# A change to a kernel

A Trainium2 kernel in Tile. Each change is traced through the code before it is run; then its result is given, and at the end why.

## The inputs

From the reference program:

~~~python
D_MODEL = 1024
BATCH = 1
SEQ = 256
DEPTH = 1
N_MEM = 256
EPS = 1e-6
FOX_HEADS = 8
FOX_HEAD_DIM = 64
FOX_WIDTH = FOX_HEADS * FOX_HEAD_DIM
Q_BLOCK = 128
GDN_HEADS = 4
GDN_HEAD_DIM = 128
GDN_WIDTH = GDN_HEADS * GDN_HEAD_DIM
CONV_WIDTH = 4
CHUNK = 64
MIX_WIDTH = FOX_WIDTH + GDN_WIDTH
IN_PROJ_SIZES = (FOX_WIDTH, FOX_WIDTH, FOX_WIDTH, FOX_HEADS,
                 GDN_WIDTH, GDN_WIDTH, GDN_WIDTH, GDN_WIDTH, GDN_HEADS, GDN_HEADS)
IN_PROJ_WIDTH = sum(IN_PROJ_SIZES)
SPLIT_POINTS = tuple(np.cumsum(IN_PROJ_SIZES)[:-1].tolist())
MEM_HEADS = 4
MEM_HEAD_DIM = D_MODEL // MEM_HEADS
D_FF = 2816
FFN_RESIDUAL_WEIGHT = 0.5
CONV_WIDTH_2 = D_MODEL
CONV_TAPS = 31
DIFF_HEADS = 8
DIFF_HEAD_DIM = 64
DIFF_V_DIM = 2 * DIFF_HEAD_DIM
QK_WIDTH = DIFF_HEADS * 2 * DIFF_HEAD_DIM
ATTN_WIDTH = DIFF_HEADS * DIFF_V_DIM
ROPE_THETA = 500000.0
ROPE_DIM = DIFF_HEAD_DIM // 4
IN_SIZES = (CONV_WIDTH_2, CONV_WIDTH_2, QK_WIDTH, QK_WIDTH, ATTN_WIDTH, D_MODEL, D_MODEL)
def setup_inputs(seed=0):
    out = dict(first_inputs(seed))
    for name, value in second_inputs(seed + 1).items():
        if name != "x":
            out[name + "_2"] = value
    return out
def setup_inputs(seed=0):
    import zlib
    import numpy as np
    out = dict(_drawn_inputs(seed))
    spreads = {}
    factors = {'ffn1_post_norm': 3.338,
     'gdn_out_norm': 3.304,
     'mix_post_norm': 2.901,
     'mem_pre_norm': 3.858,
     'mem_kv_norm': 2.733,
     'mem_post_norm': 3.343,
     'ffn2_pre_norm': 4.346,
     'ffn2_post_norm': 6.842,
     'norm1_g_2': 6.874,
     'conv_dw_b_2': 64.0,
     'conv_ln_g_2': 43.695,
     'conv_ln_b_2': 64.0,
     'b_pw2_2': 64.0,
     'q_norm_g_2': 8.0,
     'k_norm_g_2': 8.0,
     'lambda_q1_2': 64.0,
     'lambda_k1_2': 64.0,
     'lambda_q2_2': 8.0,
     'lambda_k2_2': 8.0,
     'subln_g_2': 39.775,
     'norm2_g_2': 6.784,
     'router_bias_2': 8.0}
    for name, (base, spread) in spreads.items():
        noise = np.random.default_rng([zlib.crc32(name.encode()), seed]).standard_normal(out[name].shape)
        drawn = base * np.exp(spread * noise) if base else spread * noise
        out[name] = __import__('jax').numpy.asarray(drawn.astype(out[name].dtype))
    for name, factor in factors.items():
        out[name] = (out[name] * factor).astype(out[name].dtype)
    return out
~~~

## The kernel

This version passes the check below. Parts that the changes do not touch are left out, as marked.

~~~python
import math
from contextlib import ExitStack
import concourse.bass as bass
from concourse import mybir
dt = mybir.dt
F32, F32R, I32 = dt.float32, dt.float32r, dt.int32
AF = mybir.ActivationFunctionType
ALU = mybir.AluOpType
AX = mybir.AxisListType
PSUM = bass.MemoryType.PSUM
P = 128
T = 256
D = 1024
# ... lines 14 to 26 stand in the diff
    import numpy as np
    c = np.zeros((P, CW), np.float32)
    def put(name, v):
        o, w = COFF[name]
        c[: v.shape[0], o : o + w] = v
    r, q = np.arange(P)[:, None], np.arange(P)[None, :]
    tri = r <= q
    same = r // 64 == q // 64
    put("ident", r == q)
    put("tri", tri)
    put("triblk", tri & same)
    put("blk1", same)
    put("gmask", np.where(tri & same, 0.0, NEG))
    put("lvl", np.concatenate(
        [(r // (2 * s) == q // (2 * s)) & (r % (2 * s) < s) & (q % (2 * s) >= s) for s in (1, 2, 4, 8, 16, 32)], 1))
    diag = np.where(r >= q, 0.0, NEG)
    put("fmask", np.concatenate([diag, 0 * diag, diag], 1))
    put("tris", r < q)
    put("iota1", np.broadcast_to(q + 1, (P, P)))
# ... lines 46 to 51 stand in the diff
    return np.power(500000.0, -np.arange(0, 16, 2) / 16.0).astype(np.float32)[None]
class Net:
    def __init__(self, tc, A, es):
# ... lines 55 to 61 stand in the diff
        self.ps = pool("ps", 8, space=PSUM)
        nc = self.nc
        self.ident = self.cst.tile([P, P], F32, name="ident")
        nc.sync.dma_start(self.ident, A["consts"][:, :P])
        self.mhalf = self.cst.tile([P, 64], F32, name="mhalf")
        nc.gpsimd.memset(self.mhalf, -0.5)
        self.ones = self.cst.tile([P, P], F32, name="ones")
        nc.gpsimd.memset(self.ones, 1.0)
        self.h = self.cst.tile([P, 2, D], F32, name="h")
    def c(self, name):
        o, w = COFF[name]
        return self.C[:, o - self.C0 : o - self.C0 + w]
    def load_consts(self, pool, first, last):
        self.C0 = COFF[first][0]
        n = sum(COFF[last]) - self.C0
        self.C = pool.tile([P, n], F32, name="C")
        self.nc.scalar.dma_start(self.C, self.A["consts"][:, self.C0 : self.C0 + n])
    def psum(self, name="ps"):
        return self.ps.tile([P, 512], F32, name=name, tag="ps")
    def rstd(self, ss, n, mean, out=None, mul=1.0):
        nc = self.nc
        w = ss.shape[-1]
        o = out if out is not None else self.act.tile([P, w], F32, name="rs", tag="rs", bufs=4)
        nc.gpsimd.tensor_scalar(o, ss, mean, EPS, ALU.mult, ALU.add)
        nc.gpsimd.tensor_tensor(o, o, self.mhalf[: o.shape[0], :w], ALU.pow)
# ... lines 87 to 89 left out
    def bcast(self, vec, n=D, tag="gB", bufs=2, eng=None):
        t = self.act.tile([P, n], F32, name=tag, tag=tag, bufs=bufs)
        (eng or self.nc.sync).dma_start(t, vec.broadcast_to([P, n]))
        return t
    def split(self, hi, lo, src):
        self.nc.scalar.copy(hi, src)
        self.nc.vector.tensor_sub(lo, src, hi.bitcast(F32))
    def transpose_split(self, src, hi, lo, t):
        nc = self.nc
        n = src.shape[-1] // P
        pt = self.psum("tp")
        for c in range(n):
            nc.tensor.transpose(pt[:, c * P : (c + 1) * P], src[:, c * P : (c + 1) * P], self.ident)
        pv = pt[:, : n * P].rearrange("p (c t) -> p c t", c=n)
        sl = slice(t * P, (t + 1) * P)
        self.split(hi[:, :, sl], lo[:, :, sl], pv)
    def xT(self, tag="xT", bufs=1, kc=8):
        hi = self.act.tile([P, kc, T], F32R, name=tag + "h", tag=tag + "h", bufs=bufs)
        lo = self.act.tile([P, kc, T], F32R, name=tag + "l", tag=tag + "l", bufs=bufs)
        return hi, lo
    def norm_T(self, src, gain, tag="xT"):
# ... lines 111 to 113 left out
        for t in range(2):
            for b in range(2):
                jk = self.act.tile([P, 512], F32, name="junk", tag="junk", bufs=1)
                nc.scalar.activation(jk, src[:, t, b * 512 : b * 512 + 512], AF.Square,
                                     accum_out=ss[:, t, b : b + 1])
        nc.vector.tensor_add(ss[:, :, 0], ss[:, :, 0], ss[:, :, 1])
        rs = self.rstd(ss[:, :, 0], D, 1.0 / D)
        hi, lo = self.xT(tag)
        for t in range(2):
            for b in range(2):
                xn = self.act.tile([P, 512], F32, name="xn", tag="xn", bufs=3)
                s = slice(b * 512, b * 512 + 512)
                nc.vector.scalar_tensor_tensor(xn, src[:, t, s], rs[:, t : t + 1], gB[:, s], ALU.mult, ALU.mult)
                self.transpose_split(xn, hi[:, 4 * b : 4 * b + 4], lo[:, 4 * b : 4 * b + 4], t)
        return hi, lo
    def post_norm(self, fps, gain, mul):
# ... lines 130 to 132 left out
        for t in range(2):
# ... lines 134 to 137 left out
            rs = self.rstd(ss[:, t, 0:1], D, 1.0 / D, mul=mul)
            for b in range(2):
                s = slice(b * 512, b * 512 + 512)
# ... lines 141 to 146 left out
        raw = self.wraw.tile([P, kc, n], F32, name="wraw", tag="wraw")
        nc.sync.dma_start(raw, ap.rearrange("(c p) n -> p c n", p=P))
        return self.wsplit(raw)
    def wsplit(self, raw):
        kc, n = raw.shape[1:]
        out = []
        st = min(kc, max(1, 1024 // n))
        for c in range(0, kc, st):
            hi = self.whi.tile([P, st, n], F32R, name="whi", tag="whi")
            lo = self.wlo.tile([P, st, n], F32R, name="wlo", tag="wlo")
            self.split(hi, lo, raw[:, c : c + st])
            out += [(hi[:, i], lo[:, i]) for i in range(st)]
        return out
# ... lines 160 to 172 left out
    def lin_wide(self, xT, W, last=True):
# ... lines 174 to 176 left out
        ps = [[self.psum("lw") for _ in range(2)] for _ in range(2)]
# ... lines 178 to 193 left out
    def ffn(self, n):
        nc, A = self.nc, self.A
        xT = self.norm_T(self.h, A[n + "_pre_norm"])
        wg, wu, wd = A[n + "_w_gate"][0], A[n + "_w_up"][0], A[n + "_w_down"][0]
        with self.tc.tile_pool(name="ffn", bufs=1) as pool:
            hh = pool.tile([P, DFF // P, T], F32R, name="hh")
            hl = pool.tile([P, DFF // P, T], F32R, name="hl")
# ... lines 201 to 231 left out
        pt = self.psum("tp")
# ... lines 233 to 237 left out
        return self.mp.tile([P, 4, P], F32, name=name, tag="w2", bufs=20)
    def mixer(self):
        nc, A, tc = self.nc, self.A, self.tc
        W = A["w_in"][0]
# ... lines 242 to 253 left out
    def gates(self, xT, W):
        nc, A, mp = self.nc, self.A, self.mp
# ... lines 256 to 260 left out
        wh = mp.tile([P, 8, 32], F32R, name="wsmh")
        wl = mp.tile([P, 8, 32], F32R, name="wsml")
        self.split(wh, wl, w)
        ps = self.psum("gt")
# ... lines 265 to 270 left out
        pt = self.psum("gtT")
# ... lines 272 to 309 left out
        tri, ones = self.c("tri"), self.ones
# ... lines 311 to 332 left out
        return dict(nF=nF, Fq=Fq, gl=gl, gcum=gcum, eg=eg, etail=etail, beta=beta)
    def gdn_inputs(self, xT, W, g):
        nc, A, mp = self.nc, self.A, self.mp
# ... lines 336 to 338 left out
        for gi, nm in enumerate(("k", "q", "v")):
# ... lines 340 to 351 left out
            for t in range(2):
# ... lines 353 to 355 left out
                pv = pt.rearrange("p (h d) -> p h d", h=4)
# ... lines 357 to 410 left out
    def gdn_decay(self, g, t, out):
        nc, mp = self.nc, self.mp
# ... lines 413 to 415 left out
        pg = self.psum("G")
        nc.tensor.matmul(pg, self.ones, gtri.rearrange("p h c -> p (h c)"), start=True, stop=True)
        pv = pg.rearrange("p (h c) -> p h c", h=4)
# ... lines 419 to 427 left out
        nc, mp = self.nc, self.mp
# ... lines 429 to 464 left out
        nc, mp = self.nc, self.mp
# ... lines 466 to 474 left out
        ps = [self.psum("fv") for _ in range(2)]
# ... lines 476 to 480 left out
    def fox(self, qkv, g, mT):
        nc, mp = self.nc, self.mp
        q, k, v = qkv
        fmask = self.c("fmask")
# ... lines 485 to 526 left out
    def gdn(self, g, tk, mT):
        nc, A, mp = self.nc, self.A, self.mp
# ... lines 529 to 531 left out
        S = None
        for t in range(2):
            TT = tk["TT", t]
            pu, pw = self.psum("u"), self.psum("w")
# ... lines 536 to 543 left out
            for hf in range(2):
# ... lines 545 to 548 left out
                else:
                    pv = self.psum("ws")
# ... lines 551 to 571 left out
                S = S2
# ... lines 573 to 583 left out
    def memory(self):
        nc, A, tc = self.nc, self.A, self.tc
        with tc.tile_pool(name="mem", bufs=1) as mp:
# ... lines 587 to 589 left out
            W = A["mem_w_kv"][0]
# ... lines 591 to 608 left out
            for h in range(4):
# ... lines 610 to 614 left out
                p = mp.tile([P, 2, T], F32, name="mp", tag="mp", bufs=2)
                mx = mp.tile([P, 2], F32, name="mmx", tag="mmx", bufs=2)
                sm = mp.tile([P, 2], F32, name="msm", tag="msm", bufs=2)
                pv = ps.rearrange("p (t k) -> p t k", t=2)
# ... lines 619 to 643 left out
        nc, A, tc = self.nc, self.A, self.tc
# ... lines 645 to 655 left out
                    w = self.wraw.tile([P, 2048], F32, name="wraw", tag="wraw")
# ... lines 657 to 675 left out
    def norm_mod_T(self, gain, i):
        nc, A = self.nc, self.A
        g = self.act.tile([8, P], F32, name="rowsT", tag="rowsT", bufs=2)
        nc.scalar.dma_start(g, gain.rearrange("o (c p) -> (o c) p", p=P))
        pt = self.psum("tp")
# ... lines 681 to 684 left out
        sh = self.modc[:, 8 * i : 8 * i + 8]
# ... lines 686 to 693 left out
        hi, lo = self.xT()
# ... lines 695 to 709 left out
    def block(self):
        nc, A, tc = self.nc, self.A, self.tc
        W = A["w_in_2"][0]
# ... lines 713 to 751 left out
        nc, A, mp = self.nc, self.A, self.mp
# ... lines 753 to 776 left out
    def conv_norm(self, y):
        nc, A, mp = self.nc, self.A, self.mp
# ... lines 779 to 786 left out
        pv = self.psum("var")
# ... lines 788 to 800 left out
        hi, lo = self.xT()
# ... lines 802 to 806 left out
    def rope_tables(self):
        nc, A, mp = self.nc, self.A, self.mp
        pi = mp.tile([P, 2], I32, name="posi")
# ... lines 810 to 832 left out
    def diff_proj(self, xT, W):
        nc, A, mp = self.nc, self.A, self.mp
        cs, sn = self.rope_tables()
        out = []
        for nm, c0, g, mul in (("q", 2048, "q_norm_g_2", 0.125), ("k", 3072, "k_norm_g_2", 1.0)):
# ... lines 838 to 841 left out
            for b in range(2):
                ps = [self.psum("dq") for _ in range(2)]
                self.lin_tok(xT, W, c0 + 512 * b, 512, ps)
                for t in range(2):
# ... lines 846 to 863 left out
                    for c in range(4):
                        nc.tensor.transpose(pt[:, c * P : (c + 1) * P],
                                            x[:, 2 * c : 2 * c + 2].rearrange("p g d -> p (g d)"), self.ident)
                    nc.scalar.copy(dT[:, 4 * b : 4 * b + 4, t * P : (t + 1) * P],
                                   pt.rearrange("p (c q) -> p c q", c=4))
            out.append(dT)
        v = mp.tile([P, 2, D], F32, name="dv")
        for b in range(2):
            ps = [self.psum("dv") for _ in range(2)]
            self.lin_tok(xT, W, 4096 + 512 * b, 512, ps)
# ... lines 874 to 876 left out
    def diff_attn(self, at, sg):
        nc, A, mp = self.nc, self.A, self.mp
        qT, kT, v = at
        lam = []
        for i in ("1", "2"):
            a = mp.tile([P, 64], F32, name="la" + i)
            b = mp.tile([P, 64], F32, name="lb" + i)
            nc.scalar.dma_start(a, A["lambda_q%s_2" % i].broadcast_to([P, 64]))
            nc.scalar.dma_start(b, A["lambda_k%s_2" % i].broadcast_to([P, 64]))
            e = mp.tile([P, 1], F32, name="le" + i)
            nc.vector.tensor_mul(a, a, b)
            nc.vector.tensor_reduce(e, a, AX.X, ALU.add)
            nc.scalar.activation(e, e, AF.Exp)
            lam.append(e)
# ... lines 891 to 894 left out
        nc.scalar.dma_start(gB, A["subln_g_2"].broadcast_to([P, P]))
        self.load_consts(mp, "fmask", "fmask")
        fm = self.C
        spans = ((0, 0, P), (1, P, 3 * P))
        for hg in range(2):
            po = [self.psum("do") for _ in range(2)]
            for j in range(4):
                h = hg * 4 + j
                s = mp.tile([P, 2, 3 * P], F32, name="ds", tag="ds", bufs=2)
                mx = mp.tile([P, 2, 2], F32, name="dmx", tag="dmx", bufs=2)
                sm = mp.tile([P, 2, 2], F32, name="dsm", tag="dsm", bufs=2)
                for m in range(2):
                    r = slice(64 * m, 64 * m + 64)
                    pS = self.psum("ds")
# ... lines 909 to 912 left out
                for t, a, e in spans:
                    nc.vector.tensor_reduce(mx[:, t], s[:, :, a:e], AX.X, ALU.max, negate=True)
# ... lines 915 to 925 left out
                for i in range(3):
                    nc.tensor.transpose(pp[:, i * P : (i + 1) * P], s[:, 0, i * P : (i + 1) * P], self.ident)
                aT = mp.tile([P, 3 * P], F32, name="daT", tag="daT", bufs=2)
                nc.scalar.copy(aT, pp[:, : 3 * P])
                vh = lambda t: v[:, t, h * P : (h + 1) * P]
                o = slice(j * P, (j + 1) * P)
# ... lines 932 to 934 left out
            for t in range(2):
# ... lines 936 to 939 left out
                nc.vector.tensor_reduce(ss, v4(jk), AX.X, ALU.add)
                rs = self.rstd(ss, P, 1.0 / P, mul=1.0 - LAMBDA_INIT)
                y = self.act.tile([P, 512], F32, name="xn", tag="xn", bufs=3)
                nc.vector.tensor_mul(v4(y), v4(po[t]), rs.unsqueeze(2).broadcast_to([P, 4, P]))
                nc.vector.tensor_mul(v4(y), v4(y), gB.unsqueeze(1).broadcast_to([P, 4, P]))
                d = sg[:, t, hg * 512 : (hg + 1) * 512]
                nc.vector.tensor_mul(d, d, y)
    def moe(self):
# ... lines 948 to 954 stand in the diff
            acc = self.shared(h2T)
            self.experts(h2t, U, acc)
            gB = self.mod_row(5)
            self.add_gated(acc, gB)
            self.overflow(h2t, U, gB)
    def moe_norm(self):
        nc, A, mp = self.nc, self.A, self.mp
        gB = self.bcast(A["norm2_g_2"])
        sB = self.mod_row(4)
        hB = mp.tile([P, 2048], F32, name="shB", tag="xeh", bufs=LB)[:, :D]
        nc.sync.dma_start(hB, self.modr[24:32, :].rearrange("c p -> (c p)").unsqueeze(0).broadcast_to([P, D]))
# ... lines 966 to 973 left out
        rs = self.rstd(ss[:, :, 0], D, 1.0 / D)
        hi, lo = self.xT()
        th = mp.tile([P, 2, D], F32R, name="h2h")
        tl = mp.tile([P, 2, D], F32R, name="h2l")
        for t in range(2):
            for b in range(2):
                s = slice(b * 512, b * 512 + 512)
                xn = self.act.tile([P, 512], F32, name="xn", tag="xn", bufs=3)
                nc.vector.scalar_tensor_tensor(xn, self.h[:, t, s], rs[:, t : t + 1], gB[:, s], ALU.mult, ALU.mult)
                nc.vector.tensor_add(xn, xn, hB[:, s])
                self.transpose_split(xn, hi[:, 4 * b : 4 * b + 4], lo[:, 4 * b : 4 * b + 4], t)
                self.split(th[:, t, s], tl[:, t, s], xn)
        return (hi, lo), (th, tl)
# ... lines 987 to 996 stand in the diff
            nc.tensor.matmul(ps[:64, :T], wh[:, k], xh[:, k], start=k == 0, stop=False)
            nc.tensor.matmul(ps[:64, :T], wh[:, k], xl[:, k], start=False, stop=False)
            nc.tensor.matmul(ps[:64, :T], wl[:, k], xh[:, k], start=False, stop=k == 7)
        lg = mp.tile([64, T], F32, name="lg")
        nc.vector.tensor_copy(lg, ps[:64, :T])
        pt = self.psum("lgT")
        for t in range(2):
            nc.tensor.transpose(pt[:, t * 64 : t * 64 + 64], lg[:, t * P : (t + 1) * P], self.ident[:64, :64])
        mk = lambda n, w=64: mp.tile([P, 2, w], F32, name=n)
        bB = mp.tile([P, 64], F32, name="rbB")
        nc.scalar.dma_start(bB, A["router_bias_2"].broadcast_to([P, 64]))
        sc, ch = mk("scores"), mk("choice")
        nc.scalar.activation(sc, pt[:, : 2 * 64].rearrange("p (t e) -> p t e", t=2), AF.Sigmoid)
        nc.vector.tensor_add(ch, sc, bB.unsqueeze(1).broadcast_to([P, 2, 64]))
# ... lines 1011 to 1014 left out
        gs = mk("gs", 8)
        nc.vector.tensor_add(gs, m8[:, :, :, 0], m8[:, :, :, 1])
        c1 = mp.tile([P, 2, 8, 8], F32, name="rk1")
        c2 = mp.tile([P, 2, 8, 8], F32, name="rk2")
        gj = gs.unsqueeze(2).broadcast_to([P, 2, 8, 8])
        gi = gs.unsqueeze(3).broadcast_to([P, 2, 8, 8])
        nc.vector.tensor_tensor(c1, gj, gi, ALU.is_gt)
        nc.vector.tensor_tensor(c2, gj, gi, ALU.is_equal)
        low = self.c("low8").rearrange("p (i j) -> p i j", i=8).unsqueeze(1).broadcast_to([P, 2, 8, 8])
        nc.vector.tensor_mul(c2, c2, low)
        nc.vector.tensor_add(c1, c1, c2)
        gm = mk("gm", 8)
        nc.vector.tensor_reduce(gm, c1, AX.X, ALU.add)
        nc.vector.tensor_scalar(gm, gm, 3.5, None, ALU.is_lt)
        pen = mk("pen", 8)
        nc.vector.tensor_scalar(pen, gm, -1.0, -NEG, ALU.add, ALU.mult)
        g8 = lambda a: a.rearrange("p t (g e) -> p t g e", g=8)
        b8 = lambda a: a.unsqueeze(3).broadcast_to([P, 2, 8, 8])
        nc.vector.tensor_mul(g8(ch), g8(ch), b8(gm))
        nc.vector.tensor_add(g8(ch), g8(ch), b8(pen))
        v8, mr, sel = mk("v8", 8), mk("mr"), mk("sel")
# ... lines 1036 to 1038 left out
        nc.vector.tensor_tensor(sel, mr, ch, ALU.is_lt)
        gates, den = mk("gates"), mp.tile([P, 2], F32, name="den")
        nc.vector.tensor_mul(gates, sel, sc)
        nc.vector.tensor_reduce(den, gates, AX.X, ALU.add)
        nc.vector.reciprocal(den, den)
        for t in range(2):
            nc.vector.tensor_scalar(gates[:, t], gates[:, t], den[:, t : t + 1], 2.5, ALU.mult, ALU.mult)
        return sel, gates
# ... lines 1047 to 1053 stand in the diff
        nc.tensor.matmul(pp[:, 64:128], tris, sel[:, 1], start=False, stop=True)
        pc = self.psum("cnt")
        for t in range(2):
            nc.tensor.matmul(pc[:E, 0:1], sel[:, t], ones[:, 0:1], start=t == 0, stop=t == 1)
        pm = mp.tile([P, 2, E], F32, name="pm")
        nc.vector.scalar_tensor_tensor(pm, pp[:, 0:128].rearrange("p (t e) -> p t e", t=2), 1.0, sel,
                                       ALU.add, ALU.mult)
        pmT, gT = mp.tile([E, T], F32, name="pmT"), mp.tile([E, T], F32, name="gT")
        pt = self.psum("pmT")
# ... lines 1063 to 1128 stand in the diff
            nc.vector.tensor_mul(s, s, ps[m + 2][:, :T])
            self.split(hh[:, m], hl[:, m], s)
        return self.lin_wide((hh, hl), A["w_sh_down_2"][0], last=False)
# ... lines 1132 to 1144 stand in the diff
            self.xi = 1 - self.xi
            tag = "xTh" if self.xi else "xTl"
            xe = [self.act.tile([P, 8, 256], F32, name="xe", tag=tag, bufs=1)[:, :, :n]]
        for c in range(0, 8, 2):
            ps = self.psum("gx")
            for i in range(2):
                f = slice((c + i) * P, (c + i + 1) * P)
                j = 0
                for t in range(2):
                    for h in (th, tl):
                        nc.tensor.matmul(ps[:, i * n : (i + 1) * n], h[:, t, f], G[:, t], start=j == 0, stop=j == 3)
                        j += 1
            pv = ps[:, : 2 * n].rearrange("p (i s) -> p i s", i=2)
            if L:
                self.split(xe[0][:, c : c + 2], xe[1][:, c : c + 2], pv)
            elif c % 4:
                nc.vector.tensor_copy(xe[0][:, c : c + 2], pv)
            else:
                nc.scalar.copy(xe[0][:, c : c + 2], pv)
# ... lines 1164 to 1177 stand in the diff
                nc.tensor.transpose(pt[:, b * T + t * P : b * T + (t + 1) * P],
                                    G[:, t, b * P : (b + 1) * P].bitcast(F32), self.ident)
# ... lines 1180 to 1223 stand in the diff
        for k in range(0, 8, 2):
            for i, (hi, lo) in enumerate(self.wsplit(w[k // 4][:, k % 4 : k % 4 + 2])):
                c = k + i
# ... lines 1227 to 1324 stand in the diff
                    nc.tensor.matmul(ps, g, yh, start=True, stop=False)
                    nc.tensor.matmul(ps, g, yl, start=False, stop=True)
                    s = slice(b * 512, b * 512 + 512)
# ... lines 1328 to 1333 stand in the diff
        for t in range(2):
            self.nc.sync.dma_start(o[:, t], self.h[:, t])
def _net(tc, A, stages):
    with ExitStack() as es:
        net = Net(tc, A, es)
        net.load_x()
# ... lines 1340 to 1360 left out
norm2_g_2 w_router_2 router_bias_2 w_exp_gu_2 w_exp_down_2 w_sh_gu_2 w_sh_down_2""".split()
_STAGES = ("ffn1", "mix", "mem", "ffn2", "blk", "moe")
def kernel(**inputs):
    import numpy as np
# ... lines 1365 to 1368 left out
    arrays, A = {}, {}
    for name in _NAMES:
        a = np.ascontiguousarray(inputs[name])
        arrays["in_" + name] = a
        A[name] = nc.dram_tensor("in_" + name, a.shape, dt.from_np(a.dtype), kind="ExternalInput").ap()
    for name, a in (("consts", _consts()), ("freqs", _freqs())):
        arrays["in_" + name] = a
        A[name] = nc.dram_tensor("in_" + name, a.shape, F32, kind="ExternalInput").ap()
    A["out"] = nc.dram_tensor("out_0", (1, T, D), F32, kind="ExternalOutput").ap()
# ... lines 1378 to 1381 left out
~~~

## The check

Each version is built for the chip and then run in the instruction-level simulator with its race detector on. The run must end, and the outputs must be finite and agree with the reference within bounds. A version can fail by a data race, a semaphore race, a deadlock, NaN or inf, wrong values, a read of memory that it has not written, or a refusal by the build. The simulator fills memory that was never written with NaN and refuses most reads of bytes that still belong to an earlier tile. Tile gives a tile its slot at its first write; tiles of one tag take their slots in the order in which the code first writes them, while other ready work may be reordered; a deadlock over slots is found when the kernel is built.

## Change 1, to the kernel above

~~~diff
--- before.py
+++ after.py
@@ -14,13 +14,15 @@
 EPS = 1e-6
 DFF = 2816
 NEG = -1e30
-NL, NS = 14, 40
-WX, LB = 0, 1
+NL, NS, NQ = 14, 10, 29
+Q0 = 4 * NL + 2 * (NS + NS % 2)
+NSUB = Q0 + 4 * ((NQ + 3) // 4)
+NRAW, WX, LB = 4, 2, 1
 LAMBDA_INIT = 0.8 - 0.6 * math.exp(0.0)
 TWO_PI = (6.28125, 0.0019350051879882812, 3.0199159819567533e-07)
 COFF, CW = {}, 0
 for _n, _w in (("ident", P), ("tri", P), ("triblk", P), ("blk1", P), ("gmask", P), ("lvl", 6 * P),
-               ("fmask", 3 * P), ("tris", P), ("iota1", P), ("low8", 64), ("ecol", 1)):
+               ("fmask", 3 * P), ("tris", P), ("iota1", P), ("low8", 64), ("ecol", 1), ("sel4", 4)):
     COFF[_n] = (CW, _w)
     CW += _w
 def _consts():
@@ -46,6 +48,7 @@
     i8, j8 = np.arange(64) // 8, np.arange(64) % 8
     put("low8", np.broadcast_to(j8 < i8, (P, 64)))
     put("ecol", np.arange(P)[:, None])
+    put("sel4", r // 32 == np.arange(4)[None])
     return c
 def _freqs():
     import numpy as np
@@ -55,7 +58,7 @@
         self.tc, self.nc, self.A, self.es = tc, tc.nc, A, es
         pool = lambda name, bufs, **k: es.enter_context(tc.tile_pool(name=name, bufs=bufs, **k))
         self.cst = pool("cst", 1)
-        self.wraw = pool("wraw", 6)
+        self.wraw = pool("wraw", NRAW)
         self.whi = pool("whi", 4)
         self.wlo = pool("wlo", 4)
         self.act = pool("act", 1)
@@ -948,7 +951,7 @@
         nc, A, tc = self.nc, self.A, self.tc
         with tc.tile_pool(name="moe", bufs=1) as mp:
             self.mp = mp
-            self.load_consts(mp, "tris", "ecol")
+            self.load_consts(mp, "tris", "sel4")
             h2T, h2t = self.moe_norm()
             sel, gates = self.route(h2T)
             U = self.units(sel, gates)
@@ -987,10 +990,10 @@
     def route(self, h2T):
         nc, A, mp = self.nc, self.A, self.mp
         xh, xl = h2T
-        w = mp.tile([P, 8, 64], F32, name="wr")
+        w = mp.tile([P, 8, 64], F32, name="wr", tag="GT", bufs=4)
         nc.scalar.dma_start(w, A["w_router_2"][0].rearrange("(c p) n -> p c n", p=P))
-        wh = mp.tile([P, 8, 64], F32R, name="wrh")
-        wl = mp.tile([P, 8, 64], F32R, name="wrl")
+        wh = mp.tile([P, 8, 64], F32R, name="wrh", tag="yh", bufs=2)
+        wl = mp.tile([P, 8, 64], F32R, name="wrl", tag="yl", bufs=2)
         self.split(wh, wl, w)
         ps = self.psum("rt")
         for k in range(8):
@@ -1047,7 +1050,7 @@
     def units(self, sel, gates):
         nc, mp = self.nc, self.mp
         tris, ones, jrow = self.c("tris"), self.ones, self.c("iota1")
-        E, NSUB = 64, 2 * NL + NS
+        E = 64
         pp = self.psum("pos")
         nc.tensor.matmul(pp[:, 0:64], tris, sel[:, 0], start=True, stop=True)
         nc.tensor.matmul(pp[:, 64:128], ones, sel[:, 0], start=True, stop=False)
@@ -1063,66 +1066,56 @@
         for t in range(2):
             nc.tensor.transpose(pt[:E, t * P : (t + 1) * P], pm[:, t], self.ident)
             nc.tensor.transpose(pt[:E, T + t * P : T + (t + 1) * P], gates[:, t], self.ident)
-        nc.vector.tensor_copy(pmT, pt[:E, :T])
+        nc.scalar.copy(pmT, pt[:E, :T])
         nc.scalar.copy(gT, pt[:E, T:])
         col = lambda n, w=1: mp.tile([E, w], F32, name=n)
-        c, n, a, rem = col("cnt"), col("nSL", 2), col("na"), col("rem")
+        c, n, rem = col("cnt"), col("nSLQ", 3), col("rem")
+        hS, nL, hQ = n[:, 0:1], n[:, 1:2], n[:, 2:3]
         nc.vector.tensor_copy(c, pc[:E, 0:1])
-        nc.vector.tensor_scalar(a, c, 192.5, None, ALU.is_gt)
-        nc.vector.scalar_tensor_tensor(n[:, 1:2], c, 64.5, a, ALU.is_gt, ALU.add)
-        nc.vector.scalar_tensor_tensor(rem, n[:, 1:2], -128.0, c, ALU.mult, ALU.add)
-        nc.vector.tensor_scalar(n[:, 0:1], rem, 0.5, None, ALU.is_gt)
+        nc.vector.tensor_scalar(nL, c, 192.5, None, ALU.is_gt)
+        nc.vector.scalar_tensor_tensor(nL, c, 64.5, nL, ALU.is_gt, ALU.add)
+        nc.vector.scalar_tensor_tensor(rem, nL, -128.0, c, ALU.mult, ALU.add)
+        nc.vector.tensor_scalar(hS, rem, 32.5, None, ALU.is_gt)
+        nc.vector.scalar_tensor_tensor(hQ, rem, 0.5, hS, ALU.is_gt, ALU.subtract)
         pi = self.psum("idx")
-        nc.tensor.matmul(pi[:E, 0:2], tris[:E, :E], n, start=True, stop=True)
-        nc.tensor.matmul(pi[:E, 2:4], ones[:E, :E], n, start=True, stop=True)
-        ix = col("ix", 4)
-        nc.vector.tensor_copy(ix, pi[:E, 0:4])
+        nc.tensor.matmul(pi[:E, 0:3], tris[:E, :E], n, start=True, stop=True)
+        nc.tensor.matmul(pi[:E, 3:6], ones[:E, :E], n, start=True, stop=True)
+        ix, ix1 = col("ix", 6), col("ix1", 3)
+        nc.vector.tensor_copy(ix, pi[:E, 0:6])
+        nc.vector.tensor_scalar(ix1, pi[:E, 0:3], 1.0, None, ALU.add)
         Sel, Off = col("Sel", NSUB), col("Off", NSUB)
+        nc.gpsimd.memset(Sel, 0.0)
+        nc.gpsimd.memset(Off, 0.0)
         d, g = col("ud", NL), col("ug", NL)
-        ix1 = col("ix1", 2)
-        nc.vector.tensor_scalar(ix1, ix[:, 0:2], 1.0, None, ALU.add)
         nc.vector.tensor_scalar(d, jrow[:E, :NL], ix1[:, 1:2], None, ALU.subtract)
-        nc.vector.tensor_scalar(g, d, n[:, 1:2], None, ALU.is_lt)
+        nc.vector.tensor_scalar(g, d, nL, None, ALU.is_lt)
         nc.vector.scalar_tensor_tensor(g, d, -0.5, g, ALU.is_gt, ALU.mult)
-        nc.vector.scalar_tensor_tensor(d, d, 128.0, g, ALU.mult, ALU.mult)
+        nc.vector.tensor_scalar(d, d, 128.0, None, ALU.mult)
+        for i in range(4):
+            nc.vector.tensor_copy(Sel[:, i : 4 * NL : 4], g)
+            nc.vector.tensor_scalar(Off[:, i : 4 * NL : 4], d, 32.0 * i, None, ALU.add)
+        n128 = col("n128")
+        nc.vector.tensor_scalar(n128, nL, 128.0, None, ALU.mult)
         for i in range(2):
-            nc.vector.tensor_copy(Sel[:, i : 2 * NL : 2], g)
-            nc.vector.scalar_tensor_tensor(Off[:, i : 2 * NL : 2], g, 64.0 * i, d, ALU.mult, ALU.add)
-        n128 = col("n128")
-        nc.vector.tensor_scalar(n128, n[:, 1:2], 128.0, None, ALU.mult)
-        nc.vector.tensor_scalar(Sel[:, 2 * NL :], jrow[:E, :NS], ix1[:, 0:1], n[:, 0:1], ALU.is_equal, ALU.mult)
-        nc.vector.tensor_scalar(Off[:, 2 * NL :], Sel[:, 2 * NL :], n128, None, ALU.mult)
+            o = slice(4 * NL + i, 4 * NL + 2 * NS, 2)
+            nc.vector.tensor_scalar(Sel[:, o], jrow[:E, :NS], ix1[:, 0:1], hS, ALU.is_equal, ALU.mult)
+            nc.vector.tensor_scalar(Off[:, o], Sel[:, o], n128, 32.0 * i, ALU.mult, ALU.add)
+        o = slice(Q0, Q0 + NQ)
+        nc.vector.tensor_scalar(Sel[:, o], jrow[:E, :NQ], ix1[:, 2:3], hQ, ALU.is_equal, ALU.mult)
+        nc.vector.tensor_scalar(Off[:, o], Sel[:, o], n128, None, ALU.mult)
+        nc.vector.tensor_mul(Off, Off, Sel)
         pid = self.psum("ids")
         nc.tensor.matmul(pid[:1, :NSUB], self.c("ecol")[:E], Sel, start=True, stop=True)
         ids = mp.tile([1, NSUB], I32, name="ids")
         nc.vector.tensor_copy(ids, pid[:1, :NSUB])
         Pu, gU = self.unit_cols(pmT, gT, Sel, Off, "s")
         return dict(ids=ids, Pu=Pu, gU=gU, pmT=pmT, gT=gT, n=n, ix=ix)
-    def unit_cols(self, pmT, gT, Sel, Off, tag):
-        nc, mp = self.nc, self.mp
-        E, n = Sel.shape
-        nOff = mp.tile([E, n], F32, name="nOff" + tag)
-        nc.vector.tensor_scalar(nOff, Off, -1.0, None, ALU.mult)
-        pu = self.psum("Pu")
-        pg = self.psum("gU")
-        for t in range(2):
-            s = slice(t * P, (t + 1) * P)
-            o = slice(t * n, (t + 1) * n)
-            nc.tensor.matmul(pu[:, o], pmT[:, s], Sel, start=True, stop=False)
-            nc.tensor.matmul(pu[:, o], self.ones[:E], nOff, start=False, stop=True)
-            nc.tensor.matmul(pg[:, o], gT[:, s], Sel, start=True, stop=True)
-        Pu = mp.tile([P, 2, n], F32, name="Pu" + tag)
-        nc.vector.tensor_copy(Pu, pu[:, : 2 * n].rearrange("p (t u) -> p t u", t=2))
-        gU = mp.tile([P, 2, n, 2], F32R, name="gU" + tag)
-        pv = pg[:, : 2 * n].rearrange("p (t u) -> p t u", t=2)
-        self.split(gU[:, :, :, 0], gU[:, :, :, 1], pv)
-        return Pu, gU
     def shared(self, h2T):
         nc, A, mp = self.nc, self.A, self.mp
         ps = [self.psum("sh") for _ in range(4)]
         self.lin_feat(h2T, A["w_sh_gu_2"][0], 0, ps)
-        hh = mp.tile([P, 2, T], F32R, name="shh")
-        hl = mp.tile([P, 2, T], F32R, name="shl")
+        hh = mp.tile([P, 2, T], F32R, name="shh", tag="yh", bufs=2)
+        hl = mp.tile([P, 2, T], F32R, name="shl", tag="yl", bufs=2)
         for m in range(2):
             s = self.act.tile([P, 512], F32, name="xn", tag="xn", bufs=3)[:, :T]
             nc.scalar.activation(s, ps[m][:, :T], AF.Silu)
@@ -1132,13 +1125,12 @@
     def slots(self, h2t, Pu, gU, u0, nb, L):
         nc, mp = self.nc, self.mp
         th, tl = h2t
-        ns, n = 2 * nb, 128 * nb
+        ns, n = 4 * nb, 128 * nb
         G = mp.tile([P, 2, 256], F32R, name="G", tag="G", bufs=2)[:, :, :n]
         nc.vector.tensor_tensor(
-            G.rearrange("p t (u s) -> p t u s", s=64),
-            self.c("iota1")[:, 0:64].unsqueeze(1).unsqueeze(1).broadcast_to([P, 2, ns, 64]),
-            Pu[:, :, u0 : u0 + ns].unsqueeze(3).broadcast_to([P, 2, ns, 64]), ALU.is_equal)
-        xe = []
+            G.rearrange("p t (u s) -> p t u s", s=32),
+            self.c("iota1")[:, 0:32].unsqueeze(1).unsqueeze(1).broadcast_to([P, 2, ns, 32]),
+            Pu[:, :, u0 : u0 + ns].unsqueeze(3).broadcast_to([P, 2, ns, 32]), ALU.is_equal)
         if L:
             xe = [mp.tile([P, 8, 256], F32R, name="xe" + i, tag="xe" + i, bufs=LB)[:, :, :n] for i in "hl"]
         else:
@@ -1164,14 +1156,14 @@
         pg = self.psum("gg")
         for b in range(nb):
             for t in range(2):
-                nc.tensor.matmul(pg[:, 4 * b : 4 * b + 4], G[:, t, b * P : (b + 1) * P],
-                                 gU[:, t, u0 + 2 * b : u0 + 2 * b + 2].rearrange("p u i -> p (u i)"),
+                nc.tensor.matmul(pg[:, 8 * b : 8 * b + 8], G[:, t, b * P : (b + 1) * P],
+                                 gU[:, t, u0 + 4 * b : u0 + 4 * b + 4].rearrange("p u i -> p (u i)"),
                                  start=t == 0, stop=t == 1)
         gs = mp.tile([P, 2], F32, name="gsl", tag="gsl", bufs=4)
-        pv = pg[:, : 4 * nb].rearrange("p (b u i) -> p b u i", b=nb, u=2)
-        for i in range(2):
-            r = slice(64 * i, 64 * i + 64)
-            nc.vector.tensor_reduce(gs[r, :nb], pv[r, :, i], AX.X, ALU.add)
+        gm = mp.tile([P, 2, 4, 2], F32, name="gslm", tag="gslm", bufs=2)
+        nc.vector.tensor_mul(gm[:, :nb], pg[:, : 8 * nb].rearrange("p (b u i) -> p b u i", b=nb, u=4),
+                             self.c("sel4").unsqueeze(1).unsqueeze(3).broadcast_to([P, nb, 4, 2]))
+        nc.vector.tensor_reduce(gs[:, :nb], gm[:, :nb].rearrange("p b u i -> p b (u i)"), AX.X, ALU.add)
         pt = self.psum("GT")
         for b in range(nb):
             for t in range(2):
@@ -1180,44 +1172,43 @@
         GT = mp.tile([P, 2, T], F32R, name="GT", tag="GT", bufs=4)
         nc.scalar.copy(GT[:, :nb], pt[:, : nb * T].rearrange("p (b t) -> p b t", b=nb))
         return xe, GT, gs
-    def expert_weights(self, ids, u):
+    def expert_weights(self, ids, us):
         nc, A, mp = self.nc, self.A, self.mp
-        e = nc.sync.value_load(ids[0:1, u : u + 1], min_val=0, max_val=63)
-        gu = A["w_exp_gu_2"][0][bass.ds(e, 1)].rearrange("o (c p) n -> p (o c) n", p=P)
-        dn = A["w_exp_down_2"][0][bass.ds(e, 1)].rearrange("o (c p) n -> p (o c) n", p=P)
-        out = []
+        es = [nc.sync.value_load(ids[0:1, u : u + 1], min_val=0, max_val=63) for u in us]
+        out = [[] for _ in us]
         for i in range(3):
-            self.wi += 1
-            own = WX > 0 and self.wi % 2
-            pool, k = (mp, dict(tag="wx", bufs=WX)) if own else (self.wraw, dict(tag="wraw"))
-            sh = [P, 4, 512] if i < 2 else [P, 2, D]
-            w = pool.tile(sh, F32, name="wraw", **k)
-            nc.sync.dma_start(w, gu[:, 4 * i : 4 * i + 4] if i < 2 else dn)
-            out.append(w)
+            for j, e in enumerate(es):
+                self.wi += 1
+                own = self.wi % (NRAW + WX) < WX
+                pool, k = (mp, dict(tag="wx", bufs=WX)) if own else (self.wraw, dict(tag="wraw"))
+                w = pool.tile([P, 4, 512] if i < 2 else [P, 2, D], F32, name="wraw", **k)
+                W = A["w_exp_gu_2"] if i < 2 else A["w_exp_down_2"]
+                src = W[0][bass.ds(e, 1)].rearrange("o (c p) n -> p (o c) n", p=P)
+                nc.sync.dma_start(w, src[:, 4 * i : 4 * i + 4] if i < 2 else src)
+                out[j].append(w)
         return out
-    def glu(self, ps, gate):
+    def glu(self, ps, gate, r):
         nc, mp = self.nc, self.mp
         s = mp.tile([P, 256], F32, name="es", tag="es", bufs=3)
-        nc.scalar.activation(s, ps[:, :256], AF.Silu)
-        nc.vector.scalar_tensor_tensor(s, s, gate, ps[:, 256:], ALU.mult, ALU.mult)
+        nc.scalar.activation(s[:r], ps[:r, :256], AF.Silu)
+        nc.vector.scalar_tensor_tensor(s[:r], s[:r], gate[:r], ps[:r, 256:], ALU.mult, ALU.mult)
         pt = self.psum("ehT")
         for c in range(2):
-            nc.tensor.transpose(pt[:, c * P : (c + 1) * P], s[:, c * P : (c + 1) * P], self.ident)
-        return pt[:, :256].rearrange("p (c s) -> p c s", c=2)
-    def ysplit(self, y):
+            nc.tensor.transpose(pt[:, c * r : (c + 1) * r], s[:r, c * P : (c + 1) * P], self.ident[:r, :r])
+        return pt[:, : 2 * r].rearrange("p (c s) -> p c s", c=2)
+    def ysplit(self, y, r=P):
         yh = self.mp.tile([P, 512], F32R, name="yh", tag="yh", bufs=2)
         yl = self.mp.tile([P, 512], F32R, name="yl", tag="yl", bufs=2)
-        self.split(yh, yl, y)
-        return yh, yl
-    def scatter(self, y, GT, acc, last=False):
+        self.split(yh[:r], yl[:r], y[:r])
+        return yh[:r], yl[:r]
+    def scatter(self, y, b, GT, acc, last, r=P):
         nc = self.nc
-        for b in range(2):
-            yh, yl = self.ysplit(y[b])
-            for t in range(2):
-                g = GT[:, t * P : (t + 1) * P]
-                nc.tensor.matmul(acc[t][b], g, yh, start=False, stop=False)
-                nc.tensor.matmul(acc[t][b], g, yl, start=False, stop=last)
-    def unit_L(self, w, xe, GT, gate, acc, last=False):
+        yh, yl = self.ysplit(y, r)
+        for t in range(2):
+            g = GT[:r, t * P : (t + 1) * P]
+            nc.tensor.matmul(acc[t][b], g, yh, start=False, stop=False)
+            nc.tensor.matmul(acc[t][b], g, yl, start=False, stop=last)
+    def unit_L(self, w, xe, GT, gate, put):
         nc, mp = self.nc, self.mp
         xh, xl = xe
         ps = self.psum("eg")
@@ -1227,98 +1218,124 @@
                 nc.tensor.matmul(ps, xh[:, c], hi, start=c == 0, stop=False)
                 nc.tensor.matmul(ps, xh[:, c], lo, start=False, stop=False)
                 nc.tensor.matmul(ps, xl[:, c], hi, start=False, stop=c == 7)
-        pt = self.glu(ps, gate)
+        pt = self.glu(ps, gate, P)
         hh = mp.tile([P, 2, P], F32R, name="ehh", tag="ehh", bufs=2)
         hl = mp.tile([P, 2, P], F32R, name="ehl", tag="ehl", bufs=2)
         self.split(hh, hl, pt)
-        y = [self.psum("y") for _ in range(2)]
-        for c in range(2):
-            for hi, lo in self.wsplit(w[2][:, c : c + 1]):
-                for b in range(2):
-                    o = slice(b * 512, b * 512 + 512)
-                    nc.tensor.matmul(y[b], hh[:, c], hi[:, o], start=c == 0, stop=False)
-                    nc.tensor.matmul(y[b], hh[:, c], lo[:, o], start=False, stop=False)
-                    nc.tensor.matmul(y[b], hl[:, c], hi[:, o], start=False, stop=c == 1)
-        if acc is None:
-            return y
-        self.scatter(y, GT, acc, last)
-    def unit_S(self, wa, wb, xe, GT, gate, acc, last=False):
+        for b in range(2):
+            y = self.psum("y")
+            for c, (hi, lo) in enumerate(self.wsplit(w[2][:, :, b * 512 : b * 512 + 512])):
+                nc.tensor.matmul(y, hh[:, c], hi, start=c == 0, stop=False)
+                nc.tensor.matmul(y, hh[:, c], lo, start=False, stop=False)
+                nc.tensor.matmul(y, hl[:, c], hi, start=False, stop=c == 1)
+            put(b, y)
+    def unit_cols(self, pmT, gT, Sel, Off, tag):
         nc, mp = self.nc, self.mp
+        E, n = Sel.shape
+        nOff = mp.tile([E, n], F32, name="nOff" + tag)
+        nc.vector.tensor_scalar(nOff, Off, -1.0, None, ALU.mult)
+        pu = self.psum("Pu")
+        pg = self.psum("gU")
+        for t in range(2):
+            s = slice(t * P, (t + 1) * P)
+            o = slice(t * n, (t + 1) * n)
+            nc.tensor.matmul(pu[:, o], pmT[:, s], Sel, start=True, stop=False)
+            nc.tensor.matmul(pu[:, o], self.ones[:E], nOff, start=False, stop=True)
+            nc.tensor.matmul(pg[:, o], gT[:, s], Sel, start=True, stop=True)
+        Pu = mp.tile([P, 2, n], F32, name="Pu" + tag)
+        nc.vector.tensor_copy(Pu, pu[:, : 2 * n].rearrange("p (t u) -> p t u", t=2))
+        gU = mp.tile([P, 2, n, 2], F32R, name="gU" + tag)
+        pv = pg[:, : 2 * n].rearrange("p (t u) -> p t u", t=2)
+        self.split(gU[:, :, :, 0], gU[:, :, :, 1], pv)
+        return Pu, gU
+    def unit_multi(self, ws, n, xe, GT, gate, put):
+        nc, mp = self.nc, self.mp
+        r = n * len(ws)
         ps = self.psum("eg")
         for k in range(8):
-            for i, w in ((0, wa), (1, wb)):
-                r = slice(64 * i, 64 * i + 64)
-                nc.tensor.matmul(ps[r], xe[:, k, r], w[k // 4][:, k % 4], start=k == 0, stop=k == 7)
-        pt = self.glu(ps, gate)
+            for i, w in enumerate(ws):
+                o = slice(n * i, n * i + n)
+                nc.tensor.matmul(ps[o], xe[:, k, o], w[k // 4][:, k % 4], start=k == 0, stop=k == 7)
+        pt = self.glu(ps, gate, r)
         hT = mp.tile([P, 2, P], F32, name="ehT", tag="ehT", bufs=2)
-        nc.scalar.copy(hT, pt)
-        y = [self.psum("y") for _ in range(2)]
+        nc.scalar.copy(hT[:, :, :r], pt)
         for b in range(2):
+            y = self.psum("y")
             for c in range(2):
-                for i, w in ((0, wa), (1, wb)):
-                    r = slice(64 * i, 64 * i + 64)
-                    nc.tensor.matmul(y[b][r], hT[:, c, r], w[2][:, c, b * 512 : b * 512 + 512],
+                for i, w in enumerate(ws):
+                    o = slice(n * i, n * i + n)
+                    nc.tensor.matmul(y[o], hT[:, c, o], w[2][:, c, b * 512 : b * 512 + 512],
                                      start=c == 0, stop=c == 1)
-        self.scatter(y, GT, acc, last)
+            put(b, y)
     def experts(self, h2t, U, acc):
         ids, Pu, gU = U["ids"], U["Pu"], U["gU"]
         self.wi, self.xi = 0, 0
-        nS = NS // 2
-        seq = []
-        for i in range(max(NL, nS)):
-            seq += [("L", i)] * (i < NL) + [("S", i)] * (i < nS)
+        nS, nQ = (NS + 1) // 2, (NQ + 3) // 4
+        seq = [((i + 0.5) / NL, "L", i) for i in range(NL)]
+        seq += [((i + 0.4) / nS, "S", i) for i in range(nS)]
+        seq += [((i + 0.3) / nQ, "Q", i) for i in range(nQ)]
+        seq = [q[1:] for q in sorted(seq)]
+        first = dict(L=0, S=4 * NL, Q=Q0)
+        cnt = dict(L=NL, S=nS, Q=nQ)
         ready = {}
         for q, (kind, i) in enumerate(seq):
             last = q == len(seq) - 1
-            L = kind == "L"
-            u0 = 2 * i if L else 2 * NL + 2 * i
-            if i % 2 == 0:
-                nb = min(2, (NL if L else nS) - i)
-                ready[kind] = self.slots(h2t, Pu, gU, u0, nb, L)
+            nb = 2 if kind == "L" else 1
+            u0 = first[kind] + 4 * i
+            if i % nb == 0:
+                ready[kind] = self.slots(h2t, Pu, gU, u0, min(nb, cnt[kind] - i), kind == "L")
             xe, GT, gs = ready[kind]
-            j = i % 2
+            j = i % nb
             xj = [x[:, :, j * P : (j + 1) * P] for x in xe]
-            if L:
-                w = self.expert_weights(ids, u0)
-                self.unit_L(w, xj, GT[:, j], gs[:, j : j + 1], acc, last)
+            GTj, gate = GT[:, j], gs[:, j : j + 1]
+            if kind == "L":
+                w = self.expert_weights(ids, [u0])[0]
+                self.unit_L(w, xj, GTj, gate, lambda b, y: self.scatter(y, b, GTj, acc, last))
             else:
-                wa = self.expert_weights(ids, u0)
-                wb = self.expert_weights(ids, u0 + 1)
-                self.unit_S(wa, wb, xj[0], GT[:, j], gs[:, j : j + 1], acc, last)
+                n = 64 if kind == "S" else 32
+                k = min(NS - 2 * i, 2) if kind == "S" else min(NQ - 4 * i, 4)
+                ws = self.expert_weights(ids, [u0 + n // 32 * v for v in range(k)])
+                self.unit_multi(ws, n, xj[0], GTj, gate,
+                                lambda b, y: self.scatter(y, b, GTj, acc, last, n * k))
     def overflow(self, h2t, U, gB):
         nc, mp, tc = self.nc, self.mp, self.tc
         E = 64
         n, ix = U["n"], U["ix"]
         col = lambda nm, w=1: mp.tile([E, w], F32, name="ov" + nm)
-        cnt, nx, xs, ok, nxi = col("c"), col("n", 2), col("x", 3), col("k", 3), mp.tile([1, 1], I32, name="ovi")
+        cnt, nx, xs, ok, nxi = col("c"), col("n", 4), col("x", 4), col("k", 4), mp.tile([1, 1], I32, name="ovi")
         nc.vector.memset(cnt, 0.0)
-        nc.vector.tensor_scalar(nx[:, 0:1], ix[:, 2:3], -float(NS), 0.0, ALU.add, ALU.max)
-        nc.vector.tensor_scalar(nx[:, 1:2], ix[:, 3:4], -float(NL), 0.0, ALU.add, ALU.max)
-        nc.vector.tensor_add(nxi, nx[0:1, 0:1], nx[0:1, 1:2])
+        for i, cap in enumerate((NS, NL, NQ)):
+            nc.vector.tensor_scalar(nx[:, i : i + 1], ix[:, 3 + i : 4 + i], -float(cap), 0.0, ALU.add, ALU.max)
+        nc.vector.tensor_add(nx[:, 3:4], nx[:, 0:1], nx[:, 1:2])
+        nc.vector.tensor_add(nxi, nx[0:1, 2:3], nx[0:1, 3:4])
         nc.vector.tensor_scalar(xs[:, 0:1], ix[:, 0:1], -float(NS), nx[:, 1:2], ALU.add, ALU.add)
+        nc.vector.tensor_scalar(xs[:, 2:3], ix[:, 2:3], -float(NQ), nx[:, 3:4], ALU.add, ALU.add)
         for i in range(2):
-            nc.vector.tensor_scalar(xs[:, i + 1 : i + 2], ix[:, 1:2], i - float(NL), None, ALU.add)
-            nc.vector.tensor_scalar(ok[:, i + 1 : i + 2], n[:, 1:2], i + 0.5, None, ALU.is_gt)
+            o = slice(2 * i + 1, 2 * i + 2)
+            nc.vector.tensor_scalar(xs[:, o], ix[:, 1:2], i - float(NL), None, ALU.add)
+            nc.vector.tensor_scalar(ok[:, o], n[:, 1:2], i + 0.5, None, ALU.is_gt)
         nc.vector.tensor_scalar(ok[:, 0:1], ix[:, 0:1], NS - 0.5, n[:, 0:1], ALU.is_gt, ALU.mult)
+        nc.vector.tensor_scalar(ok[:, 2:3], ix[:, 2:3], NQ - 0.5, n[:, 2:3], ALU.is_gt, ALU.mult)
         total = nc.values_load(nxi[0:1, 0:1], min_val=0, max_val=96)
         with tc.For_i(0, total):
-            hit, sel, off = col("h", 3), col("s", 2), col("o", 2)
+            hit, sel, off = col("h", 4), col("s", 4), col("o", 4)
             nc.vector.scalar_tensor_tensor(hit, xs, cnt, ok, ALU.is_equal, ALU.mult)
             nc.vector.tensor_reduce(sel[:, 0:1], hit, AX.X, ALU.add)
-            nc.vector.tensor_copy(sel[:, 1:2], sel[:, 0:1])
-            nc.vector.scalar_tensor_tensor(off[:, 0:1], hit[:, 0:1], n[:, 1:2], hit[:, 2:3], ALU.mult, ALU.add)
+            nc.vector.tensor_copy(sel[:, 1:4], sel[:, 0:1].broadcast_to([E, 3]))
+            nc.vector.tensor_add(off[:, 0:1], hit[:, 0:1], hit[:, 2:3])
+            nc.vector.scalar_tensor_tensor(off[:, 0:1], off[:, 0:1], n[:, 1:2], hit[:, 3:4], ALU.mult, ALU.add)
             nc.vector.tensor_scalar(off[:, 0:1], off[:, 0:1], 128.0, None, ALU.mult)
-            nc.vector.scalar_tensor_tensor(off[:, 1:2], sel[:, 0:1], 64.0, off[:, 0:1], ALU.mult, ALU.add)
+            for i in range(1, 4):
+                nc.vector.scalar_tensor_tensor(off[:, i : i + 1], sel[:, 0:1], 32.0 * i, off[:, 0:1], ALU.mult, ALU.add)
             pid = self.psum("ids")
             nc.tensor.matmul(pid[:1, :1], self.c("ecol")[:E], sel[:, 0:1], start=True, stop=True)
             ids = mp.tile([1, 1], I32, name="oid")
             nc.vector.tensor_copy(ids, pid[:1, :1])
             Pu, gU = self.unit_cols(U["pmT"], U["gT"], sel, off, "o")
             xe, GT, gs = self.slots(h2t, Pu, gU, 0, 1, True)
-            w = self.expert_weights(ids, 0)
-            y = self.unit_L(w, xe, GT[:, 0], gs[:, 0:1], None)
-            for b in range(2):
-                yh, yl = self.ysplit(y[b])
+            w = self.expert_weights(ids, [0])[0]
+            def put(b, y):
+                yh, yl = self.ysplit(y)
                 for t in range(2):
                     ps = self.psum("ov")
                     g = GT[:, 0, t * P : (t + 1) * P]
@@ -1328,6 +1345,7 @@
                     v = self.act.tile([P, 512], F32, name="xn", tag="xn", bufs=3)
                     nc.vector.tensor_mul(v, ps, gB[:, s])
                     nc.vector.tensor_add(self.h[:, t, s], self.h[:, t, s], v)
+            self.unit_L(w, [x[:, :, :P] for x in xe], GT[:, 0], gs[:, 0:1], put)
             nc.vector.tensor_scalar(cnt, cnt, 1.0, None, ALU.add)
     def store(self):
         o = self.A["out"][0].rearrange("(t p) d -> p t d", p=P)
~~~

### Trace

1. The diff, in order.
 - Constants: NS 40→10, NQ=29, Q0=4·14+20=76, NSUB=76+32=108; NRAW=4, WX=2; new constant `sel4`, four columns.
 - Pool `wraw` goes from 6 to 4 buffers; tag `wx` gets 2.
 - `moe` loads `tris`..`sel4`.
 - `route`: `wr`, `wrh`, `wrl` move to tags GT, yh, yl.
 - `units`: three counts per expert (S, L, Q) and 32-row sub-units.
 - `shared`: `shh`/`shl` move to tags yh/yl.
 - `slots`: 32-row blocks, gates through `gslm`.
 - `expert_weights`: several experts per call.
 - `glu`, `ysplit`, `scatter`: row count r. `unit_L`: one `y` bank at a time. `unit_multi` replaces `unit_S`.
 - `experts`: new sequence. `overflow`: fourth column, callback `put`.

2. Constants. `put("sel4", r // 32 == np.arange(4)[None])` has shape (128,4) and the name is in COFF before CW is used. `load_consts(mp, "tris", "sel4")` ends at `sum(COFF["sel4"])`, so `self.c("sel4")` lies in C. Written before read.

3. Space. Raw weights: 6·8 KiB before, 4·8+2·8 now, equal. The router and shared tiles give up 10 KiB by joining tags with slots of 2 KiB: [P,8,64], [P,2,256] and [P,512] all take 2048 bytes. Sel, Off, nOff, Pu and gU grow by about 1.4 KiB. Net decrease.

4. Counts. c=64: nL=0, rem=64, hS=1, hQ=0. c=65: nL=1, rem=-63, both 0. c=150: nL=1, rem=22, hQ=1. c=192: nL=1, rem=64, hS. c=193: nL=2, rem=-63. T is 256, so 256 rows is the maximum. `hQ` is (rem>0.5)−hS, never negative. Every row is covered.

5. Sub-unit columns. `Sel[:, i : 4 * NL : 4]` has 14 elements for each i, matching g. The S slice (56+i, 76, 2) has 10 elements, matching `jrow[:E, :NS]`. The Q slice 76..104 has 29. Columns 105–107 keep the memset zero. Is Off nonzero where Sel is zero? `nc.vector.tensor_mul(Off, Off, Sel)` removes that. An empty column gives Pu=0, and iota1 starts at 1, so G is zero there. A token not routed has pm=0 and Pu=−Off≤0: no match. Block i of an L unit takes Pu=pm−128d−32i in 1..32: correct.

6. PSUM flags in `units`. `pi` gets two start matmuls on disjoint columns, each a whole group, so clearing bits does no harm. In `unit_cols`, `pu` finishes each t's pair before the next start. Columns: 2·108=216, below 512.

7. Gates. `pg[:, 8b:8b+8]` takes lhsT G of 128 slots and 8 gU columns; the last Q group has u0=104, columns 104..107, inside 108. Product with `sel4` as [P,nb,4,2] keeps the block s//32 of slot s and the reduce sums hi+lo over 8. One PSUM input and one SBUF input, on VectorE: legal. Correct for S too, whose expert owns two consecutive columns.

8. Weight slots. A Q group calls for 12 tiles from 6 slots. Can it deadlock? The order is i outer, j inner: tiles 1–4 are first halves, 5–8 second halves, 9–12 down weights. `own = self.wi % (NRAW + WX) < WX` makes any 6 consecutive tiles hold 2 wx and 4 wraw, so tile m follows tile m−6 in its tag. Tile 7 waits on tile 1, whose last reader is k=3; those matmuls need only tiles 1–4. Tile 8 waits on tile 2 likewise. Tiles 9–10 wait on tiles 3–4, also done at k=3; 11–12 wait on 5–6, last read at k=7, which needs tiles 5–8 only. The down matmuls need 9–12. No cycle, whatever residue wi starts with. An L unit needs 3; an S unit 6. The loads' `value_load`s read `ids`, finished earlier.

9. `unit_multi`, Q: `ps[o]` has rows 32i..32i+31, so i=3 starts at partition 96. Legal? The Trainium skill's TensorE page lists column tiles at 0/32/64/96 with the output's start partition choosing the tile. Do interleaved starts spoil each other's sums? The PSUM page gives clearing per bank × written quadrants; each 32-row output is one quadrant, each 64-row output two, so `start=k == 0` clears only its own. Different column tiles may write one bank at the same time by that page. Whether the builder infers column tile 96 by itself is not shown; this is the residual risk.

10. Last Q group: k=min(29−28,4)=1, r=32. `s[:32]` is transposed with `ident[:32,:32]` into `pt[:, c*32:(c+1)*32]`; `hT[:, :, :32]` is written and `hT[:, c, 0:32]` read; `y[0:32]` is written, `yh[:32]` split, `GT[:32]` used. No unwritten row is read. The S groups always have k=2, r=128.

11. `unit_L`. `w[2][:, :, b*512 : ...]` is [P,2,512]; st=min(2,2)=2, so one hi/lo pair per b, each 4 KiB as in the gate weights. `hh[:, c]` pairs with the c-th row block; start at c=0, stop at c=1. Full y per b.

12. Sequence. Keys: L (i+.5)/14, S (i+.4)/5, Q (i+.3)/8. Last L 0.964, last Q 0.9125, last S 0.88, so `last` falls on L13, which touches all four acc banks. L slots hold one `xeh`/`xel` for two L units; the next L slots come after both. Between L0 and L1 (0.036 to 0.107) stand only Q0 (0.0375) and S0 (0.08), so GT's four slots suffice; later pairs span 1/14 against spacings of 1/5 and 1/8, at most two others. `xe` of S/Q is used up at once, alternating xTh and xTl.

13. acc holds 4; the other 4 serve gx, gg, GT, eg, ehT and y, each released once it has been read out. `y` now takes one bank at a time. The lambdas run within their iteration, so `GTj`, `n`, `k` are the current ones.

14. Reused tags: `wrh` is read by the router matmuls, `shh` by `lin_wide`, each ending before later `yh` writes need its slot. `wr` in GT ends with its split. No hold crosses.

15. `overflow`. Totals: ix columns 3,4,5 for S, L, Q, matching the loop over (NS, NL, NQ). Order: L from 0, S after nx[1], Q after nx[3]=nx[0]+nx[1]. `xs` columns 0 S, 1 L0, 2 Q, 3 L1, all written; `ok` likewise. Offset is (hit0+hit2)·nL+hit3, times 128. `sel` and `off` columns 1–3 are written before `unit_cols`. In the loop `expert_weights` allocates three tiles with wi=160..162, residues 4, 5, 0: two wraw, one wx, all available. `put` closes over `gB` and writes h through `ov`, which finds free banks since acc has been consumed. Each unit has at most 128 rows and the gates span four columns: correct.

16. Weighing: no fault found. The riskiest new access is the matmul into `ps[96:128]`, closed by the column-tile list at 96 and the quadrant-wise clearing; next is the 12 tiles over 6 slots, closed by the i-outer load order. The forecast is a pass, with the remaining doubt on builder limits for four-way column tiles and for several dynamic addresses live at once.

Verdict before the run: it passes the check (chance of passing: 77 in 100).

### Result

The version passed the check.

## Why change 1 passed

A near version deadlocked:

~~~text
DeadlockException: Deadlock detected!
Tile wraw_9281 (needed by I-9282, InstDMACopy from kernel.py::1187) is waiting for a slot of tag 'wx' of pool 'moe' (bufs=1); all of that tag's slots are held by wraw_9277.
Tile G_9804 (needed by I-9805, InstTensorTensor from kernel.py::1130) is waiting for a slot of tag 'G' (without tag= or offset=, a tile's tag is its name) of pool 'moe' (bufs=2); all of that tag's slots are held by G_9374, G_9614.
If the tiles on a line above must be live at the same time, raise bufs= for their tag or give some of them another tag.
  line 1396, in kernel: with tile.TileContext(nc) as tc:
~~~

From that version to this one:

~~~diff
--- before.py
+++ after.py
@@ -18,5 +18,5 @@
 Q0 = 4 * NL + 2 * (NS + NS % 2)
 NSUB = Q0 + 4 * ((NQ + 3) // 4)
-WX, LB = 1, 1
+NRAW, WX, LB = 4, 2, 1
 LAMBDA_INIT = 0.8 - 0.6 * math.exp(0.0)
 TWO_PI = (6.28125, 0.0019350051879882812, 3.0199159819567533e-07)
@@ -59,5 +59,5 @@
         pool = lambda name, bufs, **k: es.enter_context(tc.tile_pool(name=name, bufs=bufs, **k))
         self.cst = pool("cst", 1)
-        self.wraw = pool("wraw", 4)
+        self.wraw = pool("wraw", NRAW)
         self.whi = pool("whi", 4)
         self.wlo = pool("wlo", 4)
@@ -991,8 +991,8 @@
         nc, A, mp = self.nc, self.A, self.mp
         xh, xl = h2T
-        w = mp.tile([P, 8, 64], F32, name="wr")
+        w = mp.tile([P, 8, 64], F32, name="wr", tag="GT", bufs=4)
         nc.scalar.dma_start(w, A["w_router_2"][0].rearrange("(c p) n -> p c n", p=P))
-        wh = mp.tile([P, 8, 64], F32R, name="wrh")
-        wl = mp.tile([P, 8, 64], F32R, name="wrl")
+        wh = mp.tile([P, 8, 64], F32R, name="wrh", tag="yh", bufs=2)
+        wl = mp.tile([P, 8, 64], F32R, name="wrl", tag="yl", bufs=2)
         self.split(wh, wl, w)
         ps = self.psum("rt")
@@ -1115,6 +1115,6 @@
         ps = [self.psum("sh") for _ in range(4)]
         self.lin_feat(h2T, A["w_sh_gu_2"][0], 0, ps)
-        hh = mp.tile([P, 2, T], F32R, name="shh")
-        hl = mp.tile([P, 2, T], F32R, name="shl")
+        hh = mp.tile([P, 2, T], F32R, name="shh", tag="yh", bufs=2)
+        hl = mp.tile([P, 2, T], F32R, name="shl", tag="yl", bufs=2)
         for m in range(2):
             s = self.act.tile([P, 512], F32, name="xn", tag="xn", bufs=3)[:, :T]
@@ -1180,5 +1180,5 @@
             for j, e in enumerate(es):
                 self.wi += 1
-                own = WX > 0 and self.wi % 2
+                own = self.wi % (NRAW + WX) < WX
                 pool, k = (mp, dict(tag="wx", bufs=WX)) if own else (self.wraw, dict(tag="wraw"))
                 w = pool.tile([P, 4, 512] if i < 2 else [P, 2, D], F32, name="wraw", **k)
~~~

The tightest place is a Q group: four experts, three tiles each, on six weight slots. `unit_multi` runs `for k in range(8)` outside `for i, w in enumerate(ws)`, so k=0 needs all four first halves before any of them can be finished and released.

`own = self.wi % (NRAW + WX) < WX` with `NRAW, WX, LB = 4, 2, 1` gives any six consecutive tiles two `wx` and four `wraw` slots. In such a group, whose tiles are last read in their own order, each of tiles 7 to 12 therefore replaces the one six earlier. The four first halves fit together, tiles 5 and 6 as well, and tiles 7 and 8 wait only for first halves read up to k=3.

The near version alternated with `self.wi % 2` and `WX` = 1. Two of the four first halves then needed the only `wx` slot. The message says so: `wraw_9281` waits for `wx` (bufs=1), held by `wraw_9277`. These are likely the fourth and second first halves of the first Q group, since one L unit has taken wi 1 to 3 and the group starts at 4. The second is read until k=3, behind a k=0 matmul that needs the fourth: a cycle. The waiting G tile is likely a later unit held behind it.

The message shows only that the slot was still held. The deciding rule, that a tile's release waits for all of its accessors and so for its last reader, is how Tile frees slots and is printed neither in the code nor in the message.

The trace in hindsight. The forecast was right. Step 8 decided it: it counted 12 tiles over 6 slots, took from the modulus that tile m follows tile m−6, and followed each wait to k=3 or k=7. The near version's message confirms that this was the real risk. Its other counts hold on recount: 108 sub-unit columns, 159 weight tiles before overflow, hence wi 160 to 162. Step 9's doubt about a matmul output starting at partition 96 is settled for the build and simulator only; the chip was not run. Step 14 rests partly on the left-out body of `lin_wide`.

To carry over. When a change makes one unit consume several experts' weights with the contraction loop outside the expert loop, check per tag that all tiles needed at the first trip fit that tag's slots at once, and that each later tile replaces one whose last reader does not need it.
